# A change to a kernel

A Trainium2 kernel in Tile for eight cores. Each change is traced through the code before it is run; then its result is given, and at the end why.

## The inputs

From the reference program:

~~~python
D_MODEL = 1024
BATCH = 1
SEQ = 1024
DEPTH = 1
HEAD_DIM = 64
N_HEADS = D_MODEL // HEAD_DIM
N_HEADS_SB = N_HEADS // 2
N_HEADS_DIL = N_HEADS - N_HEADS_SB
D_SB = N_HEADS_SB * HEAD_DIM
D_DIL = N_HEADS_DIL * HEAD_DIM
D_IN = 3 * D_SB + 3 * D_DIL
D_FF = 2816
DILATED_PATTERNS = ((128, 1), (512, 4), (2048, 16))
BLOCK = 128
ROPE_THETA = 10000.0
RMS_EPS = 1e-6
HALF_STEP = 0.5
kernel_name = 'hybrid_stickbreak_dilated_macaron'
_drawn_inputs = setup_float32
def setup_float32(seed: int = 0) -> dict:
    key = jax.random.key(0)
    ks = jax.random.split(key, 16)
    def normal(k, shape, scale):
        return jax.random.normal(k, shape, jnp.float32) * scale
    def gain(k, shape):
        return 1.0 + 0.02 * jax.random.normal(k, shape, jnp.float32)
    dm, df = D_MODEL ** -0.5, D_FF ** -0.5
    return {
        'x': normal(ks[0], (BATCH, SEQ, D_MODEL), 1.0),
        'ffn1_norm': gain(ks[1], (DEPTH, D_MODEL)),
        'ffn1_w_gate': normal(ks[2], (DEPTH, D_MODEL, D_FF), dm),
        'ffn1_w_up': normal(ks[3], (DEPTH, D_MODEL, D_FF), dm),
        'ffn1_w_down': normal(ks[4], (DEPTH, D_FF, D_MODEL), df),
        'mix_norm': gain(ks[5], (DEPTH, D_MODEL)),
        'w_in': normal(ks[6], (DEPTH, D_MODEL, D_IN), dm),
        'sb_out_norm': gain(ks[7], (DEPTH, D_SB)),
        'dil_out_norm': gain(ks[8], (DEPTH, D_DIL)),
        'w_out': normal(ks[9], (DEPTH, D_MODEL, D_MODEL), dm),
        'ffn2_norm': gain(ks[10], (DEPTH, D_MODEL)),
        'ffn2_w_gate': normal(ks[11], (DEPTH, D_MODEL, D_FF), dm),
        'ffn2_w_up': normal(ks[12], (DEPTH, D_MODEL, D_FF), dm),
        'ffn2_w_down': normal(ks[13], (DEPTH, D_FF, D_MODEL), df),
        'final_norm': gain(ks[14], (D_MODEL,)),
    }
def setup_float32(seed=0):
    import zlib
    import numpy as np
    out = dict(_drawn_inputs(seed))
    spreads = {}
    factors = {'ffn1_norm': 5.052,
     'sb_out_norm': 5.703,
     'dil_out_norm': 5.956,
     'ffn2_norm': 8.0,
     'final_norm': 2.873}
    for name, (base, spread) in spreads.items():
        noise = np.random.default_rng([zlib.crc32(name.encode()), seed]).standard_normal(out[name].shape)
        drawn = base * np.exp(spread * noise) if base else spread * noise
        out[name] = jnp.asarray(drawn.astype(out[name].dtype))
    for name, factor in factors.items():
        out[name] = (out[name] * factor).astype(out[name].dtype)
    return out
def setup_inputs():
    return {k: jnp.asarray(v).astype(jnp.bfloat16) for k, v in setup_float32(0).items()}
~~~

## The kernel

This version passes the check below.

~~~python
import numpy as np
import ml_dtypes
import concourse.bass as bass
import concourse.tile as tile
from concourse import mybir
from concourse.libnrt import (
    PhysicalAddress,
    get_dma_mask_from_physical,
    logical_to_physical_core_id,
)
BF = mybir.dt.bfloat16
FP = mybir.dt.float16
F32 = mybir.dt.float32
I32 = mybir.dt.int32
ALU = mybir.AluOpType
ACT = mybir.ActivationFunctionType
AX = mybir.AxisListType
ENG = mybir.EngineType
GROUPS = [list(range(8))]
D, S, EPS = 1024, 1024, 1e-6
NK = 8
NM = 11
def input_shard_spec():
    return {
        "ffn1_w_gate": (None, None, "hbm"),
        "ffn1_w_up": (None, None, "hbm"),
        "ffn1_w_down": (None, "hbm", None),
        "ffn2_w_gate": (None, None, "hbm"),
        "ffn2_w_up": (None, None, "hbm"),
        "ffn2_w_down": (None, "hbm", None),
    }
def _tables():
    half = 32
    inv = 10000.0 ** (-np.arange(half, dtype=np.float64) / half)
    ang = np.arange(S, dtype=np.float64)[None, :] * inv[:, None]
    cos = np.concatenate([np.cos(ang)] * 2, 0)
    sin = np.concatenate([np.sin(ang)] * 2, 0)
    one = np.ones((64, S))
    cos = np.concatenate([one, cos], 0)
    sin = np.concatenate([0.0 * one, sin], 0)
    ql = np.arange(128)[:, None]
    u = np.arange(S)[None, :]
    d = 896 + ql - u
    c = ((d >= 0) & (d <= 128)).astype(int)
    c = c + ((d >= 0) & (d <= 512) & (d % 4 == 0)) + ((d >= 0) & (d % 16 == 0))
    lnc = np.where(c > 0, 8.0 * np.log(np.maximum(c, 1)), -1e30).astype(np.float32)
    kp = np.arange(128)[:, None]
    kk = np.arange(128)[None, :]
    fold = (kp % 64 == kk % 64).astype(np.float32) / 1024
    tri = -(kp >= kk).astype(np.float16)
    ones = -np.ones((128, 128), np.float16)
    big = (1024.0 * np.eye(128)).astype(np.float16)
    neg = np.where(kp >= kk, -60000.0, 0.0).astype(np.float16)
    perm = np.zeros((128, 128), np.float32)
    for a in range(32):
        perm[64 + a + 32, 64 + a] = -1.0
        perm[64 + a, 64 + a + 32] = 1.0
    blk = np.zeros((128, 128), np.float32)
    blk[:64, 0] = 1.0 / 512
    blk[64:, 1] = 1.0 / 512
    ident = np.eye(128, dtype=np.float32)
    h = np.concatenate([tri, ones, big, neg], 1)
    b = np.concatenate([ident, perm, blk], 1).astype(ml_dtypes.bfloat16)
    cs = np.concatenate([cos, sin], 1).astype(ml_dtypes.bfloat16)
    return h, b, cs, lnc, fold
def _route(arm, to_rank):
    rank = arm.logical % 8
    dst = logical_to_physical_core_id(arm.logical - rank + to_rank(rank), arm.node_id_4)
    mask = get_dma_mask_from_physical(int(arm) % 128, dst)
    return PhysicalAddress.from_phys(dst, node_id=arm.node_id_4), rank, mask
class Flag:
    def __init__(self):
        self.t = None
class Order:
    LAT = {"PE": 0.3, "ACT": 0.2, "DVE": 0.15, "POOL": 0.1}
    AGAIN = {"PE": 0.0, "ACT": 0.1, "DVE": 0.07, "POOL": 0.0}
    def __init__(self, slots):
        self.free = dict.fromkeys(self.LAT, 0.0)
        self.slots = {k: [0.0] * n for k, n in slots.items()}
        self.turn = dict.fromkeys(slots, 0)
        self.held = {k: [] for k in slots}
        self.tasks = []
        self.table = None
        self.now = 0.0
        self.cur = None
        self.mode = "F"
    @staticmethod
    def _mode(q):
        return q[3] if len(q) > 3 else "F"
    def spawn(self, gen, prio=5, at=None):
        t = {"g": gen, "r": self.now if at is None else at, "p": prio, "q": None, "end": 0.0}
        t["same"], t["eng"] = t["r"], None
        self.tasks.append(t)
        self._advance(t)
    def _advance(self, t):
        prev, self.cur = self.cur, t
        try:
            t["q"] = next(t["g"])
        except StopIteration:
            self.tasks.remove(t)
        self.cur = prev
    def set(self, flag, delay=0.0):
        flag.t = self.cur["r"] + delay
    def rel(self, tag):
        k = self.held[tag].pop(0)
        self.slots[tag][k] = self.cur["end"]
    def run(self):
        while self.tasks:
            moved = True
            while moved:
                moved = False
                for t in list(self.tasks):
                    if t not in self.tasks:
                        continue
                    q = t["q"]
                    if q[0] == "wait" and q[1].t is not None:
                        t["r"] = max(t["r"], q[1].t)
                        t["same"] = max(t["same"], q[1].t)
                        self._advance(t)
                        moved = True
            best = None
            for t in self.tasks:
                q = t["q"]
                if q[0] == "op":
                    st = max(t["same"] if q[1] == t["eng"] else t["r"], self.free[q[1]])
                    if q[1] == "ACT" and len(q) > 3 and q[3] != self.table:
                        st += 1.3
                elif q[0] == "acq":
                    k = self.turn[q[1]]
                    if self.slots[q[1]][k] is None:
                        continue
                    st = max(t["r"], self.slots[q[1]][k])
                else:
                    continue
                late = 0.12 * t["p"]
                if q[0] == "op" and q[1] == "PE" and self._mode(q) != self.mode:
                    late += 0.4
                key = (st + late, t["p"])
                if best is None or key < best[0]:
                    best = (key, st, t)
            assert best is not None, [t["q"] for t in self.tasks]
            _, st, t = best
            q = t["q"]
            if q[0] == "acq":
                k = self.turn[q[1]]
                self.slots_free = self.slots[q[1]][k]
                self.turn[q[1]] = (k + 1) % len(self.slots[q[1]])
                self.slots[q[1]][k] = None
                self.held[q[1]].append(k)
                t["r"] = max(t["r"], st)
                t["same"] = max(t["same"], self.slots_free)
            else:
                self.now = st
                e = st + q[2]
                self.free[q[1]] = e
                if q[1] == "PE":
                    if self._mode(q) != self.mode:
                        self.mode = self._mode(q)
                        self.free[q[1]] = e = e + 0.11
                elif len(q) > 3:
                    self.table = q[3]
                t["end"] = e
                t["r"] = e + self.LAT[q[1]]
                t["eng"], t["same"] = q[1], e + self.AGAIN[q[1]]
            self._advance(t)
def kernel(tc: tile.TileContext, ins: dict, outs: list) -> None:
    nc = tc.nc
    with (
        tc.sbuf_pool(name="const", bufs=1) as cp,
        tc.sbuf_pool(name="wts", bufs=1) as wp,
        tc.sbuf_pool(name="act", bufs=1) as ap,
        tc.psum_pool(name="ps", bufs=1) as ps,
    ):
        sh = {}
        for h in range(2):
            sh["rx1", h] = ap.tile([128, 512], BF, name=f"rx1_{h}")
            sh["rx3", h] = ap.tile([128, 512], BF, name=f"rx3_{h}")
            sh["xall", h] = ap.tile([128, 8, NK, 64], BF, name=f"xall_{h}")
            sh["oall", h] = ap.tile([128, 8, 64], BF, name=f"oall_{h}")
            sh["xa", h] = ap.tile([128, 2, NK, 64], BF, name=f"xa_{h}")
        with tc.collective(
            replica_groups=GROUPS, shared_outs=[t[:] for t in sh.values()], sems=12
        ) as cc:
            with tc.manual_schedule(
                engines={ENG.PE, ENG.Activation, ENG.DVE, ENG.Pool}
            ):
                _body(nc, tc, cc, ins, outs[0], cp, wp, ap, ps, sh)
def _body(nc, tc, cc, ins, out, cp, wp, ap, ps, sh):
    th, tb, tcs, tln, tfo = _tables()
    th_d = nc.inline_tensor(th, name="tab_h")
    tb_d = nc.inline_tensor(tb, name="tab_b")
    tcs_d = nc.inline_tensor(tcs, name="tab_cs")
    tln_d = nc.inline_tensor(tln, name="tab_ln")
    tfo_d = nc.inline_tensor(tfo, name="tab_fo")
    names = [(n, h) for n in ("rx1", "ag", "a2a", "x2", "rx3", "y") for h in range(2)]
    sem = dict(zip(names, cc.sems))
    pid = nc.sync.partition_id()
    oth = nc.s_assert_within(pid + 1 - (pid % 2) * 2, 0, 7)
    def hold(d, after):
        tc.add_manual_dep(
            d.ins, after.ins.name,
            mybir.DependencyInfo(mybir.DependencyClass.Sync, mybir.DependencyReason.DATA),
            reason="prefetch behind the exchange",
        )
    class Ffn:
        def __init__(self, pre):
            self.wg = wp.tile([128, NK, NM * 128], BF, name="wg", tag="wg")
            self.wu = wp.tile([128, NK, NM * 128], BF, name="wu", tag="wu")
            self.wd = wp.tile([128, NM, D], BF, name="wd", tag="wd")
            sg = ins[pre + "_w_gate"][0].rearrange("(k p) f -> p k f", p=128)
            su = ins[pre + "_w_up"][0].rearrange("(k p) f -> p k f", p=128)
            sd = ins[pre + "_w_down"][0].rearrange("(m p) d -> p m d", p=128)
            self.src = {"g": (self.wg, sg), "u": (self.wu, su), "d": (self.wd, sd)}
        def load(self, which, a, b, k0=0, k1=NK, eng=nc.sync):
            t, s = self.src[which]
            if which == "d":
                return eng.dma_start(out=t[:, a:b, :], in_=s[:, a:b, :])
            c = slice(a * 128, b * 128)
            return eng.dma_start(out=t[:, k0:k1, c], in_=s[:, k0:k1, c])
    xin = ins["x"][0]
    early = tc.sbuf_pool(name="early", bufs=1)
    pools = [early.__enter__()]
    xt = [pools[-1].tile([128, D], BF, name=f"xt{h}") for h in range(2)]
    def load_x(h):
        nc.sync.dma_start(out=xt[h][0:64, :], in_=xin[bass.ds(pid * 64 + h * 512, 64), :])
        nc.sync.dma_start(out=xt[h][64:128, :], in_=xin[bass.ds(oth * 64 + h * 512, 64), :])
    warm = cp.tile([128, 512], BF, name="warm")
    nc.vector.memset(warm[:], 0.0)
    dummy = cp.tile([128, 1], F32, name="dummy")
    nc.scalar.activation(dummy[:], warm[:, 0:1], ACT.Sqrt)
    f1 = Ffn("ffn1")
    load_x(0)
    tabb = cp.tile([128, 384], BF, name="tabb")
    nc.scalar.dma_start(out=tabb[:], in_=tb_d[:, :])
    ident, perm, blk = tabb[:, 0:128], tabb[:, 128:256], tabb[:, 256:258]
    graw1 = cp.tile([8, 128], BF, name="graw1")
    nc.scalar.dma_start(out=graw1[:], in_=ins["ffn1_norm"][0, :].rearrange("(k p) -> k p", p=128))
    f1.load("g", 0, 2, 0, 4, nc.scalar)
    load_x(1)
    f1.load("g", 0, 2, 4, 8)
    f1.load("u", 0, 2)
    f1.load("g", 2, 4)
    f1.load("u", 2, 4)
    graw = cp.tile([8, 128], BF, name="graw")
    for nm, c0 in (("sb_out_norm", 0), ("dil_out_norm", 64)):
        nc.sync.dma_start(
            out=graw[:, c0 : c0 + 64], in_=ins[nm][0, :].rearrange("(k p) -> k p", p=64)
        )
    for a, b in ((4, 6), (6, 8), (8, 11)):
        f1.load("g", a, b)
        f1.load("u", a, b)
    for a, b in ((0, 4), (4, 8), (8, 11)):
        f1.load("d", a, b)
    xp = []
    for h in range(2):
        t = ap.tile([128, 512], BF, name=f"xp{h}")
        for c in range(2):
            nc.sync.dma_start(
                out=t[64 * c : 64 * c + 64, :],
                in_=xin[bass.ds(pid * 64 + h * 512, 64), c * 512 : c * 512 + 512],
            )
        xp.append(t)
    wide = {}
    def wide_gain(nm, src):
        t = cp.tile([128, 512], BF, name="g_" + nm)
        for c in range(2):
            nc.sync.dma_start(
                out=t[64 * c : 64 * c + 64, :],
                in_=src[c * 512 : c * 512 + 512].unsqueeze(0).to_broadcast([64, 512]),
            )
        wide[nm] = t
    wide_gain("mix", ins["mix_norm"][0])
    fold = cp.tile([128, 128], F32, name="fold")
    nc.sync.dma_start(out=fold[:], in_=tfo_d[:, :])
    win = cp.tile([128, NK, 384], BF, name="win")
    win_src = ins["w_in"][0].rearrange("(k p) f -> p k f", p=128)
    for slot, grp in enumerate((0, 3, 1, 4, 2, 5)):
        nc.sync.dma_start(
            out=win[:, :, slot * 64 : slot * 64 + 64],
            in_=win_src[:, :, bass.ds(pid * 64 + grp * 512, 64)],
        )
    gain = cp.tile([128, 16], F32, name="gain")
    epst = cp.tile([128, 1], F32, name="epst")
    nc.gpsimd.memset(epst[:], EPS)
    nhalf = cp.tile([128, 1], F32, name="nhalf")
    nc.gpsimd.memset(nhalf[:], -0.5)
    qscale = cp.tile([128, 1], F32, name="qscale")
    nc.gpsimd.memset(qscale[0:64, :], 0.125)
    nc.gpsimd.memset(qscale[64:128, :], 1.0)
    first_half = (-2, 2)
    SLOTS = dict(g=2, u=2, c=2, o=1, e=1)
    od = Order(SLOTS | dict(w=4, p=2, pT=2))
    def pst(shape, dtype, name, tag):
        return ps.tile(shape, dtype, name=name, tag=tag, bufs=SLOTS[tag])
    def wt(shape, dtype, name, bufs=1):
        return ap.tile(shape, dtype, name=name, tag=name, bufs=bufs)
    def lt(shape, dtype, name, bufs=1):
        return pools[-1].tile(shape, dtype, name=name, tag=name, bufs=bufs)
    def flags(*names):
        return {(n, h): Flag() for n in names for h in range(2)}
    fl = flags(
        "xT", "hT", "hT2", "rx1", "own1", "xall", "q", "k", "v", "sps", "oall", "xa", "rx3", "own3"
    )
    def op(e, us, table=None):
        return ("op", e, us) if table is None else ("op", e, us, table)
    def wait(f):
        return ("wait", f)
    def acq(tag):
        return ("acq", tag)
    def act(cols):
        return 0.06 + cols * 0.00084
    def rstd(ss, n, name, tag=None):
        y = wt(list(ss.shape), F32, "y" + name)
        v = wt(list(ss.shape), F32, "v" + name)
        yield op("DVE", 0.07)
        nc.vector.tensor_scalar(v[:], ss, EPS, None, op0=ALU.add)
        yield op("POOL", 0.35 + 0.16 * ss.shape[1])
        nc.gpsimd.tensor_tensor(
            y[:], v[:], nhalf[:].to_broadcast(list(ss.shape)), op=ALU.pow
        )
        if tag:
            od.rel(tag)
        return y
    def rstd_act(ss, n, name, tag=None):
        y = wt(list(ss.shape), F32, "y" + name)
        yield op("ACT", 0.2, "sqrt")
        nc.scalar.activation(y[:], ss, ACT.Sqrt, scale=1.0 if tag else 1.0 / n, bias=epst[:])
        if tag:
            od.rel(tag)
        yield op("DVE", 0.07)
        nc.vector.reciprocal(y[:], y[:])
        return y
    def gate_up(f, rhs, hT, a, b, fast, tags, done, prio):
        c = b - a
        yield acq(tags[0])
        pg = pst([128, 4, 128], F32, "pg", tags[0])
        yield acq(tags[1])
        pu = pst([128, 4, 128], F32, "pu", tags[1])
        mid = Flag()
        for w, p in ((f.wg, pg), (f.wu, pu)):
            for m in range(c):
                yield op("PE", 0.53)
                for k in range(NK):
                    nc.tensor.matmul(
                        p[:, m, :], w[:, k, (a + m) * 128 : (a + m + 1) * 128], rhs(k),
                        start=(k == 0), stop=(k == NK - 1),
                    )
            if p is pg:
                od.set(mid)
        full = Flag()
        od.set(full)
        def evict():
            sg = wt([128, 4, 128], F32, "sg", bufs=2)
            yield wait(mid)
            if fast:
                yield op("ACT", act(c * 128), "silu")
                nc.scalar.activation(sg[:, :c, :], pg[:, :c, :], ACT.Silu)
                od.rel(tags[0])
                yield wait(full)
                yield op("DVE", 0.07 + c * 0.1)
                nc.vector.tensor_tensor(hT[:, a:b, :], sg[:, :c, :], pu[:, :c, :], op=ALU.mult)
                od.rel(tags[1])
            else:
                yield op("ACT", act(c * 128), "exp")
                nc.scalar.activation(sg[:, :c, :], pg[:, :c, :], ACT.Tanh, scale=0.5)
                yield op("DVE", 0.07 + c * 0.133)
                nc.vector.scalar_tensor_tensor(
                    sg[:, :c, :], sg[:, :c, :], 1.0, pg[:, :c, :], op0=ALU.add, op1=ALU.mult
                )
                od.rel(tags[0])
                yield wait(full)
                yield op("DVE", 0.07 + c * 0.133)
                nc.vector.tensor_tensor(hT[:, a:b, :], sg[:, :c, :], pu[:, :c, :], op=ALU.mult)
                od.rel(tags[1])
            if done is not None:
                od.set(done)
        od.spawn(evict(), prio, at=mid.t)
    last_down = [None]
    def down(f, hT, own):
        t0 = 0 if own else 64
        yield acq("c")
        po = pst([128, 512], F32, "pdn", "c")
        for m in range(NM):
            yield op("PE", 0.268, "C")
            for c in range(2):
                last_down[0] = nc.tensor.matmul(
                    po[64 * c : 64 * c + 64, :], hT[:, m, t0 : t0 + 64],
                    f.wd[:, m, c * 512 : c * 512 + 512], start=(m == 0), stop=(m == NM - 1),
                )
        return po
    def to_peer(dst, src, sm):
        inc = None
        for arm in tc.SwitchCoreId([ENG.Pool], n=128):
            pa, rank, mask = _route(arm, lambda r: r ^ 1)
            cc.remote_dma(
                dst, src, remote_sem=sm, pid=pa.pnc, routing_id=pa.rid, dma_engine_mask=mask
            )
            inc = mask.bit_count()
        cc.wait_inc(sm, inc, acquire=[dst])
    def send_partner(po, rx, sm, factor, flag):
        tx = wt([128, 512], BF, "tx")
        yield op("ACT", act(512))
        nc.scalar.activation(tx[:], po[:], ACT.Copy, scale=factor)
        od.rel("c")
        yield op("POOL", 1.0)
        to_peer(rx[:], tx[:], sm)
        od.set(flag, 1.0)
    def norm_of(x, name, by_act=False):
        ss = wt([128, 1], F32, "ss" + name)
        junk = wt([128, 512], BF, "junk")
        yield op("ACT", act(512) + 0.1)
        nc.scalar.activation(junk[:], x[:], ACT.Square, accum_out=ss[:])
        yield acq("e")
        pf = pst([128, 1], F32, "pf", "e")
        yield op("PE", 0.15)
        nc.tensor.matmul(pf[:], fold[:], ss[:], start=True, stop=True)
        return (yield from (rstd_act if by_act else rstd)(pf[:], D, name, "e"))
    def transposed(x, r, dst, g):
        xn = []
        for b in range(2):
            cols = slice(256 * b, 256 * b + 256)
            xn.append(wt([128, 256], BF, f"xn{b}"))
            yield op("DVE", 0.33)
            nc.vector.scalar_tensor_tensor(
                xn[b][:], x[:, cols], r[:], g[:, cols], op0=ALU.mult, op1=ALU.mult
            )
        yield acq("e")
        pt = pst([128, 4, 128], BF, "ptx", "e")
        for b in range(2):
            yield op("PE", 0.13)
            for c in range(2):
                nc.tensor.transpose(
                    pt[:, 2 * b + c, :], xn[b][:, c * 128 : c * 128 + 128], ident
                )
        to = dst.rearrange("p (H c) t -> p c H t", H=2)
        src = pt[:].rearrange("p c (H t) -> p c H t", H=2)
        other = Flag()
        def second():
            yield op("DVE", 0.2)
            nc.vector.tensor_copy(to[:, 2:4], src[:, 2:4])
            od.set(other)
        od.spawn(second(), -8, at=od.cur["r"])
        yield op("ACT", act(256))
        nc.scalar.copy(to[:, 0:2], src[:, 0:2])
        yield wait(other)
        od.rel("e")
    pwm = pst([128, 512], F32, "pwm", "o")
    for i in range(22):
        nc.tensor.matmul(pwm[:], warm[:, 0:128], warm[:], start=True, stop=True)
    def gains_in(src, c0, n):
        yield acq("e")
        gp = pst([128, 32], BF, "gp", "e")
        yield op("PE", 0.1)
        nc.tensor.transpose(gp[:, :n], src[:], ident[:n, :n])
        yield op("DVE", 0.1)
        nc.vector.tensor_copy(gain[:, c0 : c0 + n], gp[:, :n])
        od.rel("e")
    xT = [lt([128, NK, 128], BF, f"xT{h}") for h in range(2)]
    def first_norm(h):
        ss = wt([128, 2], F32, f"ss0{h}")
        s1 = wt([128, 1], F32, f"s10{h}")
        junk = wt([128, 512], BF, "junk")
        junkv = lt([128, 512], BF, "junkv", bufs=2)
        sq = Flag()
        def on_act():
            yield op("ACT", act(512) + 0.1)
            nc.scalar.activation(junk[:], xt[h][:, 0:512], ACT.Square, accum_out=ss[:, 0:1])
            od.set(sq)
        od.spawn(on_act(), h)
        yield op("DVE", 0.6)
        nc.vector.scalar_tensor_tensor(
            junkv[:], xt[h][:, 512:], 1.0, xt[h][:, 512:], op0=ALU.mult, op1=ALU.mult,
            accum_out=ss[:, 1:2],
        )
        yield wait(sq)
        yield op("DVE", 0.07)
        nc.vector.tensor_tensor(s1[:], ss[:, 0:1], ss[:, 1:2], op=ALU.add)
        r = yield from rstd_act(s1[:], D, f"a{h}")
        xn = lt([128, D], BF, "xn0", bufs=2)
        def half(c, done):
            cols = slice(512 * c, 512 * c + 512)
            yield op("DVE", 0.27)
            nc.vector.tensor_scalar(xn[:, cols], xt[h][:, cols], r[:], None, op0=ALU.mult)
            yield acq("c")
            pt = pst([128, 4, 128], BF, "pt0", "c")
            yield op("PE", 0.27)
            for k in range(4):
                nc.tensor.transpose(
                    pt[:, k, :], xn[:, (4 * c + k) * 128 : (4 * c + k + 1) * 128], ident
                )
            if c == 0:
                yield op("DVE", 0.6)
                nc.vector.tensor_tensor(
                    xT[h][:, 0:4, :], pt[:],
                    gain[:, 0:4].unsqueeze(2).to_broadcast([128, 4, 128]), op=ALU.mult,
                )
            else:
                yield op("ACT", 1.0)
                for k in range(4):
                    nc.scalar.activation(
                        xT[h][:, 4 + k, :], pt[:, k, :], ACT.Copy, scale=gain[:, 4 + k : 5 + k]
                    )
            od.rel("c")
            od.set(done)
        od.spawn(half(1, fl["xT", h]), h, at=od.cur["r"])
        yield from half(0, Flag())
    hT = [wt([128, NM, 128], BF, f"hT{h}") for h in range(2)]
    xr = [wt([128, 512], F32, f"xr_{h}") for h in range(2)]
    xnT = [wt([128, NK, 64], BF, f"xnT{h}") for h in range(2)]
    def finish_residual(h, po, src, rx, fac):
        base = wt([128, 512], F32, "base")
        yield op("DVE", 0.6)
        nc.vector.tensor_tensor(base[:], src[:], rx[:], op=ALU.add)
        yield op("DVE", 0.6)
        nc.vector.scalar_tensor_tensor(
            xr[h][:], po[:], fac, base[:], op0=ALU.mult, op1=ALU.add
        )
        od.rel("c")
    def first_chain(h, po):
        yield wait(fl["rx1", h])
        yield from finish_residual(h, po, xp[h], sh["rx1", h], 0.5)
        r = yield from norm_of(xr[h], f"m{h}")
        yield from transposed(xr[h], r, xnT[h][:], wide["mix"])
        yield op("POOL", 4.0)
        cc.remote_dma_broadcast_einops(
            sh["xall", h][:], xnT[h][:], remote_sem=sem["ag", h], repeat="R p k t -> S p R k t"
        )
        cc.wait_inc(sem["ag", h], 16, acquire=[sh["xall", h][:]])
        od.set(fl["xall", h], 1.0)
    late = {}
    def late_tables():
        tabh = cp.tile([128, 512], FP, name="tabh")
        ds = [nc.sync.dma_start(out=tabh[:], in_=th_d[:, :])]
        cs = cp.tile([128, 2 * S], BF, name="cs")
        ds.append(nc.sync.dma_start(out=cs[:], in_=tcs_d[:, :]))
        lnc = cp.tile([128, S], F32, name="lnc")
        ds.append(nc.sync.dma_start(out=lnc[:], in_=tln_d[:, :]))
        for d in ds:
            hold(d, last_down[0])
        late.update(tabh=tabh, cs=cs, lnc=lnc)
    def ffn1():
        def G(h, a, b, done=None):
            yield from gate_up(
                f1, lambda k: xT[h][:, k, :], hT[h], a, b, True, "gu", done, 4
            )
        def D(h):
            po = yield from down(f1, hT[h], False)
            od.spawn(send_partner(po, sh["rx1", h], sem["rx1", h], 0.5, fl["rx1", h]), -10,
                     at=od.cur["r"])
            po = yield from down(f1, hT[h], True)
            od.set(fl["own1", h])
            od.spawn(first_chain(h, po), -10, at=od.cur["r"])
        yield wait(fl["xT", 0])
        yield from G(0, 0, 2)
        yield wait(fl["xT", 1])
        yield from G(1, 0, 2)
        yield from G(0, 2, 4)
        yield from G(1, 2, 4)
        yield from G(0, 4, 8)
        yield from G(1, 4, 8)
        yield from G(0, 8, 11, fl["hT", 0])
        yield wait(fl["hT", 0])
        yield from D(0)
        late_tables()
        yield from G(1, 8, 11, fl["hT", 1])
        yield wait(fl["hT", 1])
        yield from D(1)
    f2 = None
    qT, kT, v, raw = [], [], [], {}
    mixer = tc.sbuf_pool(name="mixer", bufs=1)
    def open_mixer():
        early.__exit__(None, None, None)
        pools.append(mixer.__enter__())
        qT.extend(lt([128, 512], BF, f"qT{h}") for h in range(2))
        kT.append(lt([128, S], BF, "kT"))
        v.append(lt([128, 8, 128], BF, "v"))
    todo = []
    def prefetch_start():
        nonlocal f2
        f2 = Ffn("ffn2")
        wout = cp.tile([128, NK, D], BF, name="wout")
        wo = ins["w_out"][0].rearrange("(h r p) d -> r h p d", h=2, p=64)
        late["wout"] = wout
        cuts = ((0, 2), (2, 4), (4, 6), (6, 8), (8, 11))
        todo.extend((q,) for q in range(8))
        todo.extend((w, a, b, k, k + 4) for a, b in cuts for w in "gu" for k in (0, 4))
        todo.extend(("d", a, a + 1) for a in range(NM))
        late["wo"] = wo
    def prefetch(n, after):
        after = [after] * 3
        for _ in range(min(n, len(todo))):
            piece = todo.pop(0)
            if len(piece) > 1:
                d = f2.load(*piece)
            else:
                d = nc.sync.dma_start(
                    out=late["wout"][:, piece[0], :], in_=late["wo"][piece[0]]
                )
            hold(d, after[0])
            after = after[1:] + [d]
    def load_fgain():
        wide_gain("final", ins["final_norm"])
    scaled = Flag()
    def scale_wout():
        for q in range(8):
            w = late["wout"][:, q, :]
            if q % 2:
                yield op("DVE", 0.36)
                nc.vector.tensor_scalar(w, w, gain[:, 8 + q : 9 + q], None, op0=ALU.mult)
            else:
                yield op("ACT", act(1024))
                nc.scalar.activation(w, w, ACT.Copy, scale=gain[:, 8 + q : 9 + q])
        od.set(scaled)
    def rope(h, which, p):
        r_ = lt([128, 512], BF, "raw", bufs=2)
        yield op("ACT", act(512))
        nc.scalar.activation(
            r_[:], p[:], ACT.Copy, scale=qscale[:] if which == 0 else 1.0
        )
        od.rel("c")
        dst = qT[h][:] if which == 0 else kT[0][:, h * 512 : h * 512 + 512]
        yield acq("c")
        p = pst([128, 512], F32, "prp", "c")
        yield op("PE", 0.27)
        nc.tensor.matmul(p[:], perm, r_[:], start=True, stop=True)
        t1 = lt([128, 512], BF, "t1")
        t2 = lt([128, 512], BF, "t2")
        cs = late["cs"]
        yield op("DVE", 0.34)
        nc.vector.tensor_tensor(t1[:], r_[:], cs[:, h * 512 : h * 512 + 512], op=ALU.mult)
        yield op("DVE", 0.6)
        nc.vector.tensor_tensor(
            t2[:], p[:], cs[:, S + h * 512 : S + h * 512 + 512], op=ALU.mult
        )
        od.rel("c")
        yield op("DVE", 0.34)
        nc.vector.tensor_tensor(dst, t1[:], t2[:], op=ALU.add)
        od.set(fl["qk"[which], h])
    def v_rows(h, p):
        vT = lt([128, 512], BF, "vT", bufs=2)
        yield op("ACT", act(512))
        nc.scalar.activation(vT[:], p[:], ACT.Copy)
        od.rel("c")
        yield acq("e")
        pt = pst([128, 4, 128], BF, "pvt", "e")
        yield op("PE", 0.27)
        for t in range(4):
            nc.tensor.transpose(pt[:, t, :], vT[:, t * 128 : t * 128 + 128], ident)
        yield op("DVE", 0.34)
        nc.vector.tensor_copy(v[0][:, 4 * h : 4 * h + 4, :], pt[:])
        od.rel("e")
        od.set(fl["v", h])
    def qkv(h):
        yield wait(fl["xall", h])
        yield wait(fl["own1", 1])
        for which in range(3):
            yield acq("c")
            if h == 0 and which == 0:
                open_mixer()
            p = pst([128, 512], F32, "pqk", "c")
            first = None
            for k in range(NK):
                yield op("PE", 0.263)
                mm = nc.tensor.matmul(
                    p[:], win[:, k, 128 * which : 128 * which + 128], sh["xall", h][:, :, k, :],
                    start=(k == 0), stop=(k == NK - 1),
                )
                first = first or mm
            if which == 0:
                if h == 0:
                    prefetch_start()
                    prefetch(8, first)
                    wide_gain("ffn2", ins["ffn2_norm"][0])
                    prefetch(2, first)
                    od.spawn(scale_wout(), 0, at=od.cur["r"] + 5)
                else:
                    prefetch(len(todo), first)
                    load_fgain()
            od.spawn(rope(h, which, p) if which < 2 else v_rows(h, p), first_half[h], at=od.cur["r"])
    def sb_z(h, i):
        o = max(0, 128 * i - 512 * h)
        pz = pst([128, 512], F32, "pz", "u")
        nc.tensor.matmul(
            pz[:, o:], kT[0][0:64, 128 * i : 128 * i + 128], qT[h][0:64, o:],
            start=True, stop=True,
        )
        return pz, o
    def sb_mask(h, i, pz, o):
        if i >= 4 * h:
            nc.tensor.matmul(
                pz[:, o : o + 128], late["tabh"][:, 256:384], late["tabh"][:, 384:512],
                start=False, stop=False, skip_group_check=True,
            )
    sp, run, zms, pTs, ws = {}, {}, {}, {}, {}
    fr = {(h, i): Flag() for h in range(2) for i in range(8)}
    fs = {(h, i): Flag() for h in range(2) for i in range(8)}
    fw = {(h, i): Flag() for h in range(2) for i in range(8)}
    used = {i: Flag() for i in range(4)}
    read = {j: Flag() for j in range(4)}
    fz = [Flag() for _ in range(8)]
    fp = [Flag() for _ in range(8)]
    def softplus(h, i, pz, o):
        t = lt([128, 512], FP, f"sp{i}")
        sp[h, i] = t
        yield op("ACT", act(512 - o), "sp")
        nc.scalar.activation(t[:, o:], pz[:, o:], ACT.Softplus)
        od.rel("u")
        od.set(fs[h, i])
        if i == 0:
            od.set(fl["sps", h])
    def runs(h):
        last = 4 * h + 3
        od.set(fr[h, last])
        for i in range(last - 1, -1, -1):
            yield wait(fs[h, i + 1])
            on = max(0, 128 * (i + 1) - 512 * h)
            if i == last - 1:
                run[h, i] = (sp[h, last], on)
                od.set(fr[h, i])
                continue
            if h == 1 and i < 4:
                yield wait(used[i])
            rt = lt([128, 512], FP, f"run{i}")
            prev, po_ = run[h, i + 1]
            yield op("DVE", 0.07 + (512 - po_) * 0.00052)
            nc.vector.tensor_tensor(
                rt[:, po_:], sp[h, i + 1][:, po_:], prev[:, po_:], op=ALU.add
            )
            if on < po_:
                yield op("DVE", 0.1)
                nc.vector.tensor_copy(rt[:, on:po_], sp[h, i + 1][:, on:po_])
            run[h, i] = (rt, on)
            od.set(fr[h, i])
    def dl_max(h, j, piece, pd, c0, c1):
        if piece == 0:
            zms[j] = (
                lt([128, 128 * (j % 4 + 5)], F32, f"zm{j % 4}"),
                lt([128, 2], F32, f"m{j % 4}"),
                lt([128, 1], F32, f"mm{j % 4}"),
            )
        zm, m, mm = zms[j]
        l0 = (7 - j) * 128
        yield op("DVE", 0.07 + (c1 - c0) * 0.00104)
        nc.vector.tensor_tensor_reduce(
            zm[:, c0:c1], pd[:, : c1 - c0], late["lnc"][:, l0 + c0 : l0 + c1],
            1.0, -3.0e38, ALU.add, ALU.max, m[:, piece : piece + 1],
        )
        od.rel("g")
        if c1 == 128 * (j + 1):
            if piece == 1:
                yield op("DVE", 0.07)
                nc.vector.tensor_tensor(m[:, 0:1], m[:, 0:1], m[:, 1:2], op=ALU.max)
            yield op("DVE", 0.07)
            nc.vector.tensor_scalar(mm[:], m[:, 0:1], -0.125, None, op0=ALU.mult)
            od.set(fz[j])
    def scores(h):
        yield wait(fl["q", h])
        yield wait(fl["k", h])
        od.spawn(runs(h), first_half[h] - 1, at=od.cur["r"])
        last = 4 * h + 3
        for s in range(last + 1):
            i = last - s
            j, piece = (s, 0) if h == 0 else (4 + s // 2, s % 2)
            if h == 1 and i < 4:
                yield wait(used[i])
            if h == 1 and piece == 0:
                yield wait(read[j - 4])
            yield acq("u")
            yield acq("g")
            c0, c1 = 512 * piece, min(128 * (j + 1), 512 * piece + 512)
            w = 512 - max(0, 128 * i - 512 * h)
            yield op("PE", max(w, c1 - c0) * 0.00052, "R")
            pz, o = sb_z(h, i)
            pd = pst([128, 512], F32, "pd", "g")
            q0 = 128 * j - 512 * h
            nc.tensor.matmul(
                pd[:, : c1 - c0], qT[h][64:128, q0 : q0 + 128], kT[0][64:128, c0:c1],
                start=True, stop=True,
            )
            sb_mask(h, i, pz, o)
            od.spawn(softplus(h, i, pz, o), first_half[h] - 1, at=od.cur["r"])
            od.spawn(dl_max(h, j, piece, pd, c0, c1), first_half[h] - 1, at=od.cur["r"])
        for j in range(4 * h, 4 * h + 4):
            od.spawn(dl_row(h, j), first_half[h])
        od.spawn(sb_rows(h), first_half[h])
        od.spawn(values(h), first_half[h])
    def dl_row(h, j):
        yield wait(fl["sps", h])
        yield wait(fz[j])
        yield acq("p")
        n = 128 * (j + 1)
        zm, _, mm = zms[j]
        p = lt([128, S], BF, "p", bufs=2)
        den = lt([128, 1], F32, "den", bufs=4)
        yield op("ACT", act(n) + 0.2, "exp")
        nc.scalar.activation(
            p[:, :n], zm[:, :n], ACT.Exp, bias=mm[:], scale=0.125, accum_out=den[:]
        )
        if h == 0:
            od.set(read[j])
        yield op("DVE", 0.07)
        nc.vector.reciprocal(den[:], den[:])
        yield op("DVE", 0.07 + n * 0.0003)
        nc.vector.tensor_scalar(p[:, :n], p[:, :n], den[:], None, op0=ALU.mult)
        yield acq("c")
        pt = pst([128, 8, 128], BF, "ptd", "c")
        yield op("PE", 0.066 * (j + 1) + 0.05)
        for i in range(j + 1):
            nc.tensor.transpose(pt[:, i, :], p[:, i * 128 : i * 128 + 128], ident)
        od.rel("p")
        yield acq("pT")
        pT = lt([128, 8, 128], BF, "pT", bufs=2)
        yield op("DVE", 0.07 + n * 0.00052)
        nc.vector.tensor_copy(pT[:, : j + 1, :], pt[:, : j + 1, :])
        od.rel("c")
        pTs[j] = pT
        od.set(fp[j])
    def sb_rows(h):
        yield wait(fl["sps", h])
        for i in range(4 * h + 4):
            yield wait(fr[h, i])
            yield acq("w")
            yield acq("u")
            o = max(0, 128 * i - 512 * h)
            yield op("PE", (512 - o) * 0.00155 + 0.11, "R")
            pz, o = sb_z(h, i)
            sb_mask(h, i, pz, o)
            nc.tensor.matmul(
                pz[:, o:], late["tabh"][:, 0:128], sp[h, i][:, o:], start=False, stop=False,
                skip_group_check=True,
            )
            if (h, i) in run:
                rt, on = run[h, i]
                nc.tensor.matmul(
                    pz[:, on:], late["tabh"][:, 128:256], rt[:, on:], start=False, stop=False,
                    skip_group_check=True,
                )
            if h == 0:
                od.set(used[i])
            od.spawn(sb_exp(h, i, pz, o), first_half[h] - 1, at=od.cur["r"])
            if i >= 3:
                yield wait(fw[h, i - 3])
    def sb_exp(h, i, pz, o):
        w = lt([128, 512], BF, "w", bufs=4)
        yield op("ACT", act(512 - o), "exp")
        nc.scalar.activation(w[:, o:], pz[:, o:], ACT.Exp)
        od.rel("u")
        ws[h, i] = (w, o)
        od.set(fw[h, i])
    def values(h):
        yield wait(fl["v", h])
        yield acq("o")
        po = pst([128, 512], F32, "po", "o")
        n = 1 + h
        for s in range(4):
            sb = range(n * s, n * s + n)
            j = 4 * h + s
            for i in sb:
                yield wait(fw[h, i])
            yield wait(fp[j])
            a, b = [], []
            for i in sb:
                w, o = ws[h, i]
                a.append((po[0:64, o:], v[0][:, i, 0:64], w[:, o:], i == 0, i == 0, i > 0))
            q0 = 128 * s
            for i in range(j + 1):
                b.append(
                    (po[64:128, q0 : q0 + 128], v[0][:, i, 64:128], pTs[j][:, i, :],
                     i == 0, i == j, False)
                )
            yield op("PE", max(0.27 * n, 0.066 * (j + 1)), "C")
            while a or b:
                for x, c in ((a, 1), (b, 4)):
                    for _ in range(c):
                        if x:
                            o_, l_, r_, s_, e_, c_ = x.pop(0)
                            nc.tensor.matmul(o_, l_, r_, start=s_, stop=e_, skip_group_check=c_)
            for _ in sb:
                od.rel("w")
            od.rel("pT")
        oT = lt([128, 512], BF, "oT")
        other = Flag()
        def second():
            yield op("DVE", 0.34)
            nc.vector.tensor_copy(oT[:, 256:], po[:, 256:])
            od.set(other)
        od.spawn(second(), 0, at=od.cur["r"])
        yield op("ACT", act(256))
        nc.scalar.activation(oT[:, 0:256], po[:, 0:256], ACT.Copy)
        yield wait(other)
        od.rel("o")
        yield op("POOL", 1.2)
        cc.remote_dma_broadcast_einops(
            sh["oall", h][:], oT[:].rearrange("p (s t) -> p s t", s=8),
            remote_sem=sem["a2a", h], rearrange="R p S t -> S p R t",
        )
        cc.wait_inc(sem["a2a", h], 16, acquire=[sh["oall", h][:]])
        od.set(fl["oall", h], 1.2)
    def out_proj(h):
        yield wait(fl["oall", h])
        oall, xa = sh["oall", h], sh["xa", h]
        sq = wt([128, 8, 64], BF, "sq")
        rs = {}
        ready = Flag()
        def scales():
            yield op("DVE", 0.34)
            nc.vector.tensor_tensor(sq[:], oall[:], oall[:], op=ALU.mult)
            yield acq("c")
            pss = pst([128, 2], F32, "pss", "c")
            yield op("PE", 0.3, "C")
            for q in range(8):
                for c in range(2):
                    nc.tensor.matmul(
                        pss[64 * c : 64 * c + 64, :], sq[:, q, :], blk, start=(q == 0),
                        stop=(q == 7),
                    )
            rs["y"] = yield from rstd(pss[:], 512, "o", "c")
            od.set(ready)
        od.spawn(scales(), -16, at=od.cur["r"])
        yield wait(scaled)
        yield acq("e")
        yield acq("o")
        pw = (pst([128, 512], F32, "pwe", "e"), pst([128, 512], F32, "pwo", "o"))
        for q in range(8):
            yield op("PE", 0.268, "Q")
            for b in range(2):
                rows = slice(64 * b, 64 * b + 64)
                for c in range(2):
                    nc.tensor.matmul(
                        pw[b][64 * c : 64 * c + 64, :], oall[rows, q, :],
                        late["wout"][rows, q, c * 512 : c * 512 + 512], start=(q == 0),
                        stop=(q == 7),
                    )
        yield wait(ready)
        for b in range(2):
            yield op("DVE", 0.6)
            nc.vector.scalar_tensor_tensor(
                xr[h][:], pw[b][:], rs["y"][:, b : b + 1], xr[h][:], op0=ALU.mult, op1=ALU.add
            )
            od.rel("eo"[b])
        r = yield from norm_of(xr[h], "f")
        yield from transposed(xr[h], r, xa[:, 0], wide["ffn2"])
        yield op("POOL", 1.0)
        to_peer(xa[:, 1], xa[:, 0], sem["x2", h])
        od.set(fl["xa", h], 1.0)
    yalls = [sh["xall", h][:].rearrange("p r k t -> p r (k t)") for h in range(2)]
    yo = [wt([128, 512], BF, f"yo{h}") for h in range(2)]
    def to_first(h):
        yall = yalls[h]
        sm = sem["y", h]
        for arm in tc.SwitchCoreId([ENG.Pool], n=128):
            pa, rank, mask = _route(arm, lambda r: 0)
            cc.remote_dma(
                yall[:, rank, :], yo[h][:], remote_sem=sm, pid=pa.pnc, routing_id=pa.rid,
                dma_engine_mask=mask,
            )
            if rank == 0:
                base = arm.logical
                total = sum(
                    get_dma_mask_from_physical(
                        logical_to_physical_core_id(base + q, arm.node_id_4), int(arm) % 128
                    ).bit_count()
                    for q in range(8)
                )
                cc.wait_inc(sm, total, acquire=[yall[:, :, :]])
    def final(h, po):
        yield wait(fl["rx3", h])
        yield from finish_residual(h, po, xr[h], sh["rx3", h], 0.25)
        r = yield from norm_of(xr[h], "y", h == 1)
        yield op("DVE", 0.6)
        nc.vector.scalar_tensor_tensor(
            yo[h][:], xr[h][:], r[:], wide["final"][:], op0=ALU.mult, op1=ALU.mult
        )
        yield op("POOL", 1.2)
        to_first(h)
        for c in range(2):
            if h == 1 and c == 1:
                yield op("ACT", 0.1)
            (nc.sync, nc.scalar if h == 1 else nc.sync)[c].dma_start(
                out=out[0, h * 512 : h * 512 + 512, c * 512 : c * 512 + 512].rearrange(
                    "(r t) f -> t r f", t=64
                ),
                in_=yalls[h][64 * c : 64 * c + 64, :, :],
            )
    def ffn2():
        tags = {0: "gg", 1: "gu"}
        for h in range(2):
            yield wait(fl["xa", h])
            for a, b in ((0, 4), (4, 8), (8, 11)):
                yield from gate_up(
                    f2, lambda k: sh["xa", h][:, :, k, :], hT[h], a, b, False, tags[h],
                    fl["hT2", h] if b == NM else None, 4,
                )
            if h == 1:
                yield op("ACT", 0.05, "sqrt")
                nc.scalar.activation(dummy[:], epst[:], ACT.Sqrt)
            yield wait(fl["hT2", h])
            po = yield from down(f2, hT[h], False)
            od.spawn(send_partner(po, sh["rx3", h], sem["rx3", h], 0.25, fl["rx3", h]), 0,
                     at=od.cur["r"])
            po = yield from down(f2, hT[h], True)
            od.spawn(final(h, po), 0, at=od.cur["r"])
    od.table = "sqrt"
    od.free.update(PE=7.0, ACT=4.0, DVE=2.0)
    od.spawn(gains_in(graw1, 0, 8), 0, at=4.0)
    od.spawn(gains_in(graw, 8, 8), 0, at=22.0)
    od.spawn(first_norm(0), 0, at=5.1)
    od.spawn(first_norm(1), 1, at=6.3)
    od.spawn(ffn1(), 4)
    for h in range(2):
        od.spawn(qkv(h), first_half[h] + 1)
        od.spawn(scores(h), first_half[h])
        od.spawn(out_proj(h), -9)
    od.spawn(ffn2(), 6)
    od.run()
    mixer.__exit__(None, None, None)
~~~

## The check

Each version is built for the chip and then run in the instruction-level simulator with its race detector on. The run must end, and the outputs must be finite and agree with the reference within bounds. A version can fail by a data race, a semaphore race, a deadlock, NaN or inf, wrong values, a read of memory that it has not written, or a refusal by the build. The simulator fills memory that was never written with NaN and refuses most reads of bytes that still belong to an earlier tile. Tile gives a tile its slot at its first write; tiles of one tag take their slots in the order in which the code first writes them, while other ready work may be reordered; a deadlock over slots is found when the kernel is built. The race detector takes semaphore waits and drains, with what follows from them, as order. Queue order serves between TensorE's matmuls and transposes, except in the row-tile case below; on another engine it does not order a compute instruction's write after an earlier compute instruction's read, whatever the distance. It also counts as data races, when nothing orders them, two engines on one PSUM bank and 32-partition quadrant, reads included; two matmuls from different row tiles of one tiling mode into one bank and quadrant; and two Pool instructions in which different Q7 cores both read or both write the same 16 partitions, the cores being counted from each operand's start partition. A wait on an engine's compute instruction covers its earlier compute instructions. Most reads of SBUF or PSUM bytes last written under another tensor's name are refused, padding included.

## Change 1, to the kernel above

~~~diff
--- before.py
+++ after.py
@@ -73,6 +73,7 @@
         self.t = None
 class Order:
     LAT = {"PE": 0.3, "ACT": 0.2, "DVE": 0.15, "POOL": 0.1}
+    WINDOW = 0.3
     AGAIN = {"PE": 0.0, "ACT": 0.1, "DVE": 0.07, "POOL": 0.0}
     def __init__(self, slots):
         self.free = dict.fromkeys(self.LAT, 0.0)
@@ -118,13 +119,16 @@
                         t["same"] = max(t["same"], q[1].t)
                         self._advance(t)
                         moved = True
-            best = None
+            ready = []
             for t in self.tasks:
                 q = t["q"]
+                rank = t["p"]
                 if q[0] == "op":
                     st = max(t["same"] if q[1] == t["eng"] else t["r"], self.free[q[1]])
                     if q[1] == "ACT" and len(q) > 3 and q[3] != self.table:
                         st += 1.3
+                    if q[1] == "PE" and self._mode(q) != self.mode:
+                        rank += 3
                 elif q[0] == "acq":
                     k = self.turn[q[1]]
                     if self.slots[q[1]][k] is None:
@@ -132,14 +136,13 @@
                     st = max(t["r"], self.slots[q[1]][k])
                 else:
                     continue
-                late = 0.12 * t["p"]
-                if q[0] == "op" and q[1] == "PE" and self._mode(q) != self.mode:
-                    late += 0.4
-                key = (st + late, t["p"])
-                if best is None or key < best[0]:
-                    best = (key, st, t)
-            assert best is not None, [t["q"] for t in self.tasks]
-            _, st, t = best
+                ready.append((st, rank, t, q[1]))
+            assert ready, [t["q"] for t in self.tasks]
+            first = min(ready, key=lambda c: c[0])
+            st, _, t, _ = min(
+                (c for c in ready if c[3] == first[3] and c[0] <= first[0] + self.WINDOW),
+                key=lambda c: (c[1], c[0]),
+            )
             q = t["q"]
             if q[0] == "acq":
                 k = self.turn[q[1]]
@@ -289,7 +292,7 @@
     nc.gpsimd.memset(qscale[64:128, :], 1.0)
     first_half = (-2, 2)
     SLOTS = dict(g=2, u=2, c=2, o=1, e=1)
-    od = Order(SLOTS | dict(w=4, p=2, pT=2))
+    od = Order(SLOTS | dict(w=4, p=2, pT=2, t=1, raw=3))
     def pst(shape, dtype, name, tag):
         return ps.tile(shape, dtype, name=name, tag=tag, bufs=SLOTS[tag])
     def wt(shape, dtype, name, bufs=1):
@@ -600,6 +603,9 @@
             after = after[1:] + [d]
     def load_fgain():
         wide_gain("final", ins["final_norm"])
+    def preload():
+        yield op("ACT", 0.1, "sp")
+        nc.scalar.activation(dummy[:], epst[:], ACT.Softplus)
     scaled = Flag()
     def scale_wout():
         for q in range(8):
@@ -612,7 +618,8 @@
                 nc.scalar.activation(w, w, ACT.Copy, scale=gain[:, 8 + q : 9 + q])
         od.set(scaled)
     def rope(h, which, p):
-        r_ = lt([128, 512], BF, "raw", bufs=2)
+        yield acq("raw")
+        r_ = lt([128, 512], BF, "raw", bufs=3)
         yield op("ACT", act(512))
         nc.scalar.activation(
             r_[:], p[:], ACT.Copy, scale=qscale[:] if which == 0 else 1.0
@@ -623,11 +630,13 @@
         p = pst([128, 512], F32, "prp", "c")
         yield op("PE", 0.27)
         nc.tensor.matmul(p[:], perm, r_[:], start=True, stop=True)
+        yield acq("t")
         t1 = lt([128, 512], BF, "t1")
         t2 = lt([128, 512], BF, "t2")
         cs = late["cs"]
         yield op("DVE", 0.34)
         nc.vector.tensor_tensor(t1[:], r_[:], cs[:, h * 512 : h * 512 + 512], op=ALU.mult)
+        od.rel("raw")
         yield op("DVE", 0.6)
         nc.vector.tensor_tensor(
             t2[:], p[:], cs[:, S + h * 512 : S + h * 512 + 512], op=ALU.mult
@@ -635,6 +644,7 @@
         od.rel("c")
         yield op("DVE", 0.34)
         nc.vector.tensor_tensor(dst, t1[:], t2[:], op=ALU.add)
+        od.rel("t")
         od.set(fl["qk"[which], h])
     def v_rows(h, p):
         vT = lt([128, 512], BF, "vT", bufs=2)
@@ -668,6 +678,7 @@
                 first = first or mm
             if which == 0:
                 if h == 0:
+                    od.spawn(preload(), 9, at=od.cur["r"])
                     prefetch_start()
                     prefetch(8, first)
                     wide_gain("ffn2", ins["ffn2_norm"][0])
@@ -944,7 +955,7 @@
         to_peer(xa[:, 1], xa[:, 0], sem["x2", h])
         od.set(fl["xa", h], 1.0)
     yalls = [sh["xall", h][:].rearrange("p r k t -> p r (k t)") for h in range(2)]
-    yo = [wt([128, 512], BF, f"yo{h}") for h in range(2)]
+    yo = xp
     def to_first(h):
         yall = yalls[h]
         sm = sem["y", h]
~~~

### Trace

1. Hunks, in order.
 - `WINDOW = 0.3`: a class constant of the build-time emitter `Order`.
 - `run()`: the choice of the next task becomes "earliest start picks the resource, then lowest rank among that resource's candidates within 0.3"; a PE mode change adds 3 to the rank. It alters the emission order on PE, ACT, DVE and Pool, and the order of slot acquisition.
 - `od = Order(... t=1, raw=3)`: two new model tags.
 - `preload()`: one ACT Softplus, `epst` to `dummy`, [128,1] F32.
 - `rope`: `acq("raw")` with `raw` going from 2 to 3 buffers; `acq("t")` around `t1`/`t2`; matching `rel` calls.
 - `qkv`: spawns `preload()` at priority 9 on h=0, which=0.
 - `yo = xp`: two [128,512] BF tiles removed; the x residual tiles are reused as final send buffers.

2. Selection mechanics. `first` is the minimum start; `c[3]` is the engine or tag name, and the two sets do not collide ("PE" against "g", "raw"). The set always contains `first` itself, so `min` is never empty, and equal keys fall to the earlier task in the list. No queued op is dropped; each loop trip advances one task. Every data dependency emitted so far still precedes its user if the generators order it by yields or flags. The places without a flag therefore need tracing.

3. Is `gain[:, 0:8]` still written before `half` reads it? No flag links them.
 - PE is free at 7.0, and `gains_in` has its PE op at 7.0 with rank 0.
 - `first_norm(0)`: DVE 5.1–5.7, square on ACT to 5.69, add near 5.89, Sqrt near 6.11–6.31, reciprocal near 6.51. The window lets that reciprocal pass `first_norm(1)`, which starts at 6.3 with rank 1. `half(0)` takes DVE 6.65–6.92, so its transposes are ready near 7.07.
 - On PE 7.0 beats 7.07 at equal rank, so gains come first. The gain copy is ready at 7.4 on DVE; `half(0)`'s multiply is ready near 7.67. Both have rank 0, so the smaller start wins, and a tie goes to `gains_in`, spawned earlier. The write comes first.

4. Does G read `xT[h]` before `half(0)` writes columns 0:4, given that only `half(1)` sets `fl["xT", h]`? For h=0 the DVE multiply is emitted at about 7.67, while `half(1)`'s ACT op starts near 7.9, lasts 1.0, and sets the flag near 9.1. For h=1 the same stages fall near 10.8 (DVE) and 12 (flag); the competing evictions have rank 4 against 1. The DVE write is emitted well before the PE read, and Tile then supplies the semaphore.

5. `raw` and `t`. There are four ropes: q0, k0, q1, k1. The sequence is acquire raw, ACT copy, `rel("c")`, acquire c, PE, acquire t, DVE, `rel("raw")`, DVE, `rel("c")`, DVE, `rel("t")`.
 - Can t be held in a cycle? Its holder already has raw and c and needs only three DVE ops, so it always ends.
 - Can raw block c? First trip: q0 takes raw slot 0. Middle: k0 and q1 take 1 and 2. Last: k1 holds one c bank as `p` and waits for raw while three ropes want c. The other c bank is at worst with the v projection, whose `v_rows` needs only ACT before `od.rel("c")`. One rope then gets c and finishes. No cycle.
 - Physical side: `raw` is read by PE and then by the t1 multiply; `rel("raw")` comes after both. The fourth first write is emitted only after a release. `t1` and `t2` have one buffer each, and the next rope's first write follows `rel("t")`, after the last read by the add. These acquisitions close what a freer order could have opened.

6. Other single-buffer tags under the new order.
 - `sg` (2 buffers): a third eviction needs the u slot that the first releases after its last read of `sg`. In the h=0 "gg" case g has two slots released pg then pu, in acquisition order.
 - `sp{i}` and `run{i}` for h=1 wait on `used[i]`; `zm` waits on `read[j - 4]`; `den` reuse follows `rel("p")`.
 - `tx`, `oT`, `xn0`/`xn1` have no guard, but their two halves are separated by several microseconds of PE or exchange work, far above 0.3.

7. Can the pT and o slots lock up? `values` consumes j in order and pT has two slots. `dl_row` tasks of one half share a rank and are spawned in j order; `fz[j]` is set in that order too, since a delayed scalar op ties with the next `dl_max` and wins on list order. So j=0,1 take pT, then 2,3. For h=1, `read[3]` precedes `scores(1)` finishing, so earlier rows already hold p.
 - `out_proj(0)` may hold e and o while `scales` wants c. `scales` is spawned first, has one 0.34 DVE op and rank -16, whereas rows j=6,7 need an Exp, two DVE ops and transposes before c can fill behind pT. The blocking arrangement is not reached on these durations.

8. `open_mixer` closes `early`. `qkv(0)` waits `fl["own1", 1]`, set after all of ffn1's PE reads of `xT` are emitted; `qkv(1)` waits the later `xall` and has rank 3 against -1. `early` has no later user.

9. `preload`: ACT reads SBUF and writes SBUF, which is legal. `epst` is written by Pool memset at the start. `dummy` is never read; its other writes are on ACT, and Tile tracks the overlap. Its ACT neighbours only see a different table. Softplus of 1e-6 is finite, about 0.693.

10. `yo = xp`: shape, dtype and pool are the same, and the name stays `xp{h}`. Writers are two sync DMAs per tile; the reader is `base[:] = src + rx` on DVE in `first_chain`. The new writer is the DVE product in `final`. DVE queue order does not order that write after the read, so is there a semaphore path? The next DVE op writes `xr[h]`; ACT Square waits on it; PE fold waits on ACT; the DVE add in `rstd` waits on PE. A wait on the `xr` op covers the earlier `base` read, so the write is ordered. Then Pool's `remote_dma` reads `yo[h][:]` after the full 128×512 write, and nothing rewrites it. `xp` is not a shared exchange output, so no peer writes it.

11. Space: `ap` loses 2 × 1024 bytes per partition and the mixer pool gains 1024, a net saving.

12. PSUM: reordering cannot place two live tiles in one bank, and readers still precede reuse through tile dependencies. Row-tile pairs stay in separate banks: `pz` and `pd`, `pw[0]` and `pw[1]`.

13. Weighing. No certain fault was found. The remaining risk is an emission order, too long to run fully by hand, that stalls on a slot (D). The riskiest new access is the DVE write into `xp`, closed by the chain through `nc.scalar.activation(junk[:], x[:], ACT.Square, ...)` in `norm_of`. The forecast is that the version passes.

Verdict before the run: it passes the check (chance of passing: 80 in 100).

### Result

The version passed the check.

## Why change 1 passed

A near version deadlocked:

~~~text
concourse.bass_interp.DeadlockException: Deadlock detected!
Tile t1_1162 (needed by I-1168, InstTensorTensor from kernel.py::636) is waiting for a slot of tag 't1' (without tag= or offset=, a tile's tag is its name) of pool 'mixer' (bufs=1); all of that tag's slots are held by t1_1139.
If the tiles on a line above must be live at the same time, raise bufs= for their tag or give some of them another tag.
Core 0, ins I-1170, InstTensorTensor from kernel.py::643 deadlocked waiting for instruction I-1168, InstTensorTensor from kernel.py::636 to start in instruction I-1170
[cut]
~~~

From that version to this one:

~~~diff
--- before.py
+++ after.py
@@ -293,5 +293,5 @@
     first_half = (-2, 2)
     SLOTS = dict(g=2, u=2, c=2, o=1, e=1)
-    od = Order(SLOTS | dict(w=4, p=2, pT=2))
+    od = Order(SLOTS | dict(w=4, p=2, pT=2, t=1, raw=3))
     def pst(shape, dtype, name, tag):
         return ps.tile(shape, dtype, name=name, tag=tag, bufs=SLOTS[tag])
@@ -619,5 +619,6 @@
         od.set(scaled)
     def rope(h, which, p):
-        r_ = lt([128, 512], BF, "raw", bufs=2)
+        yield acq("raw")
+        r_ = lt([128, 512], BF, "raw", bufs=3)
         yield op("ACT", act(512))
         nc.scalar.activation(
@@ -630,4 +631,5 @@
         yield op("PE", 0.27)
         nc.tensor.matmul(p[:], perm, r_[:], start=True, stop=True)
+        yield acq("t")
         t1 = lt([128, 512], BF, "t1")
         t2 = lt([128, 512], BF, "t2")
@@ -635,4 +637,5 @@
         yield op("DVE", 0.34)
         nc.vector.tensor_tensor(t1[:], r_[:], cs[:, h * 512 : h * 512 + 512], op=ALU.mult)
+        od.rel("raw")
         yield op("DVE", 0.6)
         nc.vector.tensor_tensor(
@@ -642,4 +645,5 @@
         yield op("DVE", 0.34)
         nc.vector.tensor_tensor(dst, t1[:], t2[:], op=ALU.add)
+        od.rel("t")
         od.set(fl["qk"[which], h])
     def v_rows(h, p):
@@ -952,5 +956,5 @@
         od.set(fl["xa", h], 1.0)
     yalls = [sh["xall", h][:].rearrange("p r k t -> p r (k t)") for h in range(2)]
-    yo = [wt([128, 512], BF, f"yo{h}") for h in range(2)]
+    yo = xp
     def to_first(h):
         yall = yalls[h]
~~~

The easiest break is `t1` in `rope`. It has one buffer, and its last reader is the same rope's add, `nc.vector.tensor_tensor(dst, t1[:], t2[:], op=ALU.add)`. The PE, ACT, DVE and Pool instructions sit under `tc.manual_schedule`, so DVE runs in the order in which `Order.run` emits. If a second rope's first write of `t1` is emitted before the first rope's add, that write waits for a slot which only an add behind it on DVE can free.

The near version met exactly this. `t1_1162`, needed by I-1168, waits while `t1_1139` holds the only slot. I-1170 waits for I-1168. The hunk headers put the `t1` multiply at the first quoted position and the add at the second. Which two ropes met is not named.

This version yields `acq("t")` before the tiles are made and calls `od.rel("t")` after the add is emitted. With `t=1`, `run` skips the second rope at `if self.slots[q[1]][k] is None:`, so its multiply follows the add. The holder already has its other slots and needs only DVE turns.

The starting kernel also had one-buffer `t1` and no `acq`. Only the order that its old choice by start plus `late` produced kept the ropes apart there. The rule comes from the message and the code.

On a chip. No chip run of this version is shown, and a pass in the simulator leaves that open.

The trace in hindsight. The forecast was right. Step 5 decided it: the next rope's first write follows `rel("t")`, after the add.

Step 3 has false times. "square on ACT to 5.69": `on_act` is spawned with `self.now` at 0.0, so it runs 4.0 to 4.59. The add then starts at 5.77, Sqrt at 5.99 and the reciprocal at 6.39, against 5.89, 6.11 and 6.51. "ready near 7.07": `half(0)` takes DVE 6.53–6.80, not 6.65–6.92, and its transposes are ready at 6.95, so both PE ops start at 7.0. That is a tie at equal rank, won by `gains_in` only by list order; the conclusion stands.

Steps 4, 6 and 7 lean on estimated times. The build settles that no slot cycle arises for this order.

To carry over. When a change alters the order in which a kernel emits instructions under manual scheduling, check every single-buffer tag for something that keeps the next tile's first write behind the previous tile's last reader on the same engine queue.
